# A change to a kernel

A Trainium2 kernel in Tile. Each change is traced through the code before it is run; then its result is given, and at the end why.

## The inputs

From the reference program:

~~~python
D_MODEL = 1024
BATCH = 1
SEQ = 256
DEPTH = 1
CHUNK = 64
Q_BLOCK = 128
EPS = 1e-6
ROPE_THETA = 10000.0
DA_HEADS = 4
DA_HEAD_DIM = 64
DA_V_DIM = 2 * DA_HEAD_DIM
DA_QK_WIDTH = DA_HEADS * 2 * DA_HEAD_DIM
DA_WIDTH = DA_HEADS * DA_V_DIM
HG_HEADS = 4
HG_KEY_DIM = 128
HG_V_DIM = 128
HG_WIDTH = HG_HEADS * HG_KEY_DIM
N_BRANCHES = 2
IN_SPLITS = [DA_QK_WIDTH, DA_QK_WIDTH, DA_WIDTH,
             HG_WIDTH, HG_WIDTH, HG_HEADS * HG_V_DIM, HG_HEADS * HG_V_DIM,
             D_MODEL, D_MODEL]
IN_COLS = sum(IN_SPLITS)
N_EXPERTS = 32
TOP_K = 4
D_EXPERT = D_MODEL
SWIGLU_LIMIT = 7.0
SWIGLU_ALPHA = 1.702
MOE_BLOCK = 256
kernel_name = "hybrid_diffattn_hgrn2_moe_block"
_drawn_inputs = setup_inputs
def setup_inputs(seed: int = 0) -> dict:
    key = jax.random.key(seed)
    ks = jax.random.split(key, 32)
    nrm = lambda k, shape, s: jax.random.normal(k, shape, jnp.float32) * s
    gain = lambda k, shape: 1.0 + 0.05 * jax.random.normal(k, shape, jnp.float32)
    L, D, E = DEPTH, D_MODEL, N_EXPERTS
    return {
        "x": nrm(ks[0], (BATCH, SEQ, D), 1.0),
        "c": nrm(ks[1], (BATCH, D), 1.0),
        "w_mod": nrm(ks[2], (L, D, 6 * D), 0.5 * D ** -0.5),
        "b_mod": nrm(ks[3], (L, 6 * D), 0.02),
        "norm_pre_mix": gain(ks[4], (L, D)),
        "norm_post_mix": gain(ks[5], (L, D)),
        "w_in": nrm(ks[6], (L, D, IN_COLS), D ** -0.5),
        "da_lambda_q1": nrm(ks[7], (L, DA_HEAD_DIM), 0.1),
        "da_lambda_k1": nrm(ks[8], (L, DA_HEAD_DIM), 0.1),
        "da_lambda_q2": nrm(ks[9], (L, DA_HEAD_DIM), 0.1),
        "da_lambda_k2": nrm(ks[10], (L, DA_HEAD_DIM), 0.1),
        "da_subln": gain(ks[11], (L, DA_V_DIM)),
        "hg_lb_logits": nrm(ks[12], (L + 1, HG_WIDTH), 0.1),
        "hg_norm": gain(ks[13], (L, HG_V_DIM)),
        "w_branch_a": nrm(ks[14], (L, DA_WIDTH, D), DA_WIDTH ** -0.5),
        "w_branch_b": nrm(ks[15], (L, HG_HEADS * HG_V_DIM, D), (HG_HEADS * HG_V_DIM) ** -0.5),
        "w_out": nrm(ks[16], (L, D, D), D ** -0.5),
        "norm_pre_ffn": gain(ks[17], (L, D)),
        "norm_post_ffn": gain(ks[18], (L, D)),
        "router_w": nrm(ks[19], (L, D, E), D ** -0.5),
        "router_b": nrm(ks[20], (L, E), 0.01),
        "w_gate_up": nrm(ks[21], (L, E, D, 2 * D_EXPERT), D ** -0.5),
        "b_gate_up": nrm(ks[22], (L, E, 2 * D_EXPERT), 0.02),
        "w_down": nrm(ks[23], (L, E, D_EXPERT, D), D_EXPERT ** -0.5),
        "b_down": nrm(ks[24], (L, E, D), 0.02),
    }
def setup_inputs(seed=0):
    import zlib
    import numpy as np
    out = dict(_drawn_inputs(seed))
    spreads = {}
    factors = {'da_lambda_q1': 2.699,
     'da_lambda_k1': 3.796,
     'da_lambda_q2': 8.0,
     'da_lambda_k2': 7.882,
     'hg_lb_logits': 5.893,
     'norm_post_ffn': 3.997,
     'router_b': 3.634,
     'b_gate_up': 8.0,
     'b_down': 8.0}
    for name, (base, spread) in spreads.items():
        noise = np.random.default_rng([zlib.crc32(name.encode()), seed]).standard_normal(out[name].shape)
        drawn = base * np.exp(spread * noise) if base else spread * noise
        out[name] = __import__('jax').numpy.asarray(drawn.astype(out[name].dtype))
    for name, factor in factors.items():
        out[name] = (out[name] * factor).astype(out[name].dtype)
    return out
~~~

## The kernel

This version passes the check below. Parts that the changes do not touch are left out, as marked.

~~~python
import math
from collections import deque
from contextlib import ExitStack
import numpy as np
import concourse.bass as bass
import concourse.tile as tile
from concourse import mybir
from concourse.masks import make_identity
from concourse._compat import with_exitstack
F32 = mybir.dt.float32
F32R = mybir.dt.float32r
BF16 = mybir.dt.bfloat16
# ... lines 13 to 17 left out
PSUM = bass.MemoryType.PSUM
P = 128
D = 1024
S = 256
KD = D // P
NT = S // P
NE = 32
TOPK = 4
DFF = 1024
H = 4
# ... lines 28 to 31 left out
CH = 64
C = 64
CA = 96
KI = 2
# ... lines 36 to 41 stand in the diff
    nc = tc.nc
    dump = dump or (lambda n, t: None)
    const = ctx.enter_context(tc.tile_pool(name="const", bufs=1, side="left"))
    arena = ctx.enter_context(tc.tile_pool(name="arena", bufs=1, side="left"))
    small = ctx.enter_context(tc.tile_pool(name="small", bufs=4, side="left"))
    lctx = ExitStack()
    late = lctx.enter_context(tc.tile_pool(name="late", bufs=1, side="right"))
    psa = ctx.enter_context(tc.tile_pool(name="psa", bufs=4, space=PSUM))
    psb = ctx.enter_context(tc.tile_pool(name="psb", bufs=2, space=PSUM))
    psc = ctx.enter_context(tc.tile_pool(name="psc", bufs=2, space=PSUM))
    def bank(pool, *shape):
        t = pool.tile([P, 512], F32, name="bank")
        if not shape:
            return t
# ... lines 56 to 62 stand in the diff
            held[i] = piece(i)
        return held[i]
    slots = deque()
    def use(*pieces):
        slots.clear()
        slots.extend(pieces)
    def chunk(src, *shape):
        i = slots.popleft()
        slots.append(i)
        v = part(piece(i), 0, *shape)
        nc.sync.dma_start(v, src)
        return v
    def part(t, off, *shape):
        t = ar(t) if isinstance(t, int) else t
        v = t[:, off : off + int(np.prod(shape))]
        if len(shape) == 2:
            return v.rearrange("p (a b) -> p a b", b=shape[1])
        if len(shape) == 3:
            return v.rearrange("p (a b c) -> p a b c", b=shape[1], c=shape[2])
        return v
    parts = deque((11, 12, 13))
    def split(v, n, m):
        hi = late.tile([P, 2048], F32R, name="hi", bufs=3).rearrange("p (a b) -> p a b", b=m)
        nc.scalar.copy(hi, v)
        lo = piece(parts[0], F32R).rearrange("p (a b) -> p a b", b=m)
        parts.rotate(-1)
# ... lines 89 to 96 left out
    as_rows = lambda ap: ap.rearrange("(r q) -> r q", q=P)
    one_row = lambda ap: ap.rearrange("(o q) -> o q", o=1)
    crow = late.tile([KD, P], F32, name="crow")
    nc.sync.dma_start(crow, as_rows(a["c"]))
    x = const.tile([P, NT, D], F32, name="x")
    nc.sync.dma_start(x, a["x"].rearrange("(t p) d -> p t d", p=P))
    vec = late.tile([P, P], F32, name="vec")
    nc.vector.memset(vec, 0.0)
    nc.scalar.dma_start(vec[32:48], as_rows(a["b_mod"][0 : 2 * D]))
    nc.scalar.dma_start(vec[0:8], as_rows(a["norm_pre_mix"]))
    nc.scalar.dma_start(vec[8:16], as_rows(a["norm_pre_ffn"]))
# ... lines 108 to 139 stand in the diff
    def rot(n, *shape):
        t, off, size, bufs = {"t0": (4, 0, 512, 2), "t1": (4, 1024, 512, 2), "t2": (5, 0, 512, 2), "at": (5, 1024, 256, 2)}[n]
        turn[n] = (turn.get(n, -1) + 1) % bufs
        return part(t, off + size * turn[n], *shape)
    def rstd_of(ss, n, dim):
        v = small.tile([P, 8], F32, name="rs_v")[:, :n]
        r = small.tile([P, 8], F32, name="rs_r")[:, :n]
        nc.vector.tensor_scalar(v, ss, 1.0 / dim, EPS, ALU.mult, ALU.add)
        nc.gpsimd.tensor_tensor(r, v, mhalf[:, :n], ALU.pow)
# ... lines 149 to 164 stand in the diff
    rx = rstd_of(ssx, NT, D)
    for t in range(NT):
        nc.vector.tensor_scalar(xn2[:, t], x[:, t], rx[:, t : t + 1], None, ALU.mult)
    sh1, sc1 = modc[:, 0:8], modc[:, 8:16]
    def mod_loads(h):
        ws = []
        for i in range(KD // 2):
            w = part(piece(slots.popleft()), 0, 2, 2, 512)
# ... lines 173 to 176 left out
    def mod_half(h, ws):
        pm = bank(psb)
        for i, w in enumerate(ws):
            for j in range(4):
                nc.tensor.matmul(pm[32 * j : 32 * j + 32], csx[:, 2 * i + j % 2], w[:, j // 2, j % 2], start=i == 0, stop=i == KD // 2 - 1)
        m = late.tile([P, 512], F32, name="modrow")
        nc.scalar.copy(m, pm)
        ptm = bank(psb, 4, P)
        for i in range(4):
            nc.tensor.transpose(ptm[:, i], m[:, i * P : (i + 1) * P], ident)
        src = ptm.rearrange("p i (m k r) -> p k m i r", m=2, k=2)[..., 0]
        of_half = lambda v: v.rearrange("p (m k) -> p m k", m=2)[:, :, 4 * h : 4 * h + 4]
        nc.vector.tensor_tensor(of_half(modc[:, 0:16]), src[:, 0], of_half(cols[:, 32:48]), ALU.add)
        nc.vector.tensor_tensor(of_half(modc[:, 0:16]), of_half(modc[:, 0:16]), src[:, 1], ALU.add)
        ks = slice(4 * h, 4 * h + 4)
        nc.vector.scalar_tensor_tensor(sa1[:, ks], sc1[:, ks], 1.0, npm[:, ks], ALU.add, ALU.mult)
    def transposed_cols(src, kp, pool):
        ph = bank(pool, 2, S)
        for k in range(2):
            for t in range(NT):
                nc.tensor.transpose(ph[:, k, t * P : (t + 1) * P], src[:, t, (2 * kp + k) * P : (2 * kp + k + 1) * P], ident)
        return ph
    hTh, hTl = (part(piece(i, F32R), 0, KD, S) for i in (14, 15))
    def normed(kp):
        ph = transposed_cols(xn2, kp, psc)
        f = late.tile([P, 512], F32, name="f", bufs=2).rearrange("p (k s) -> p k s", k=2)
        for i in range(2):
            ki = slice(2 * kp + i, 2 * kp + i + 1)
            nc.scalar.activation(hTh[:, 2 * kp + i], ph[:, i], AF.Identity, bias=sh1[:, ki], scale=sa1[:, ki])
            nc.vector.tensor_scalar(f[:, i], ph[:, i], sa1[:, ki], sh1[:, ki], ALU.mult, ALU.add)
        ks = slice(2 * kp, 2 * kp + 2)
# ... lines 208 to 212 left out
    def proj(w):
        pp = [bank(psa) for t in range(NT)]
        for kh, (wh, wl) in enumerate(w):
            for t in range(NT):
                ts = slice(t * P, (t + 1) * P)
# ... lines 218 to 221 left out
    def proj_T(pp, kh, w):
        wh, wl = w
        for h in range(H):
            hs = slice(h * P, (h + 1) * P)
# ... lines 226 to 231 left out
    for kp in (0, 1):
        normed(kp)
    use(8, 9)
    pf, pq = ([bank(psa, 2, S) for hp in range(2)] for i in range(2))
# ... lines 236 to 241 left out
    proj_T(pq, 0, wq)
    for kp in (2, 3):
        normed(kp)
    wf, wq = win_half(4, 1), win_half(3, 1)
# ... lines 246 to 257 stand in the diff
    bb = part(2, 0, 2, DFF)[0:96]
    hb = ar(3).bitcast(BF16)[0:96, 0:DFF]
    for n in range(2):
        ns = slice(n * DFF, (n + 1) * DFF)
        for i in range(3):
            nc.gpsimd.dma_start(bb[32 * i : 32 * i + 32, 0], a["b_gate_up"][:, ns])
        nc.gpsimd.tensor_copy(hb, bb[:, 0])
        nc.gpsimd.tensor_tensor(bb[:, 1], bb[:, 0], hb, ALU.subtract)
        nc.gpsimd.tensor_copy(bgu[0:32, ns], hb[0:32])
        nc.gpsimd.tensor_copy(bgu[32:64, ns], bb[32:64, 1])
# ... lines 268 to 336 stand in the diff
    nc.vector.tensor_scalar(olb, lb, -1.0, 1.0, ALU.mult, ALU.add)
    ft = t4("s0")
    for hp in range(2):
        nc.scalar.activation(ft[:, 2 * hp : 2 * hp + 2], pf[hp], AF.Sigmoid)
# ... lines 341 to 344 left out
    for h in range(H):
        nc.vector.tensor_scalar(ft[:, h], ft[:, h], olb[:, h : h + 1], lb[:, h : h + 1], ALU.mult, ALU.add)
    lf, kk_, reset, G = t4("s2"), t4("s3"), t4("s4"), t4("s5")
# ... lines 348 to 350 left out
    nc.vector.tensor_scalar(kk_, ft, -1.0, 1.0, ALU.mult, ALU.add)
    flat = lambda t: t.rearrange("p h s -> p (h s)")
    nc.vector.tensor_tensor_scan(flat(G), flat(reset), flat(lf), 0.0, ALU.mult, ALU.add)
    eG, qt = t4("s6"), t4("s7")
# ... lines 355 to 357 left out
    nc.scalar.activation(kt, G, AF.Exp, scale=-1.0)
    nc.vector.tensor_tensor(kt, kk_, kt, ALU.mult)
    by_chunk = lambda t: t.rearrange("p h (n c) -> p (h n) c", c=CH)
    nc.vector.tensor_tensor(by_chunk(kd), by_chunk(G)[:, :, CH - 1 : CH].to_broadcast([P, 4 * H, CH]), by_chunk(G), ALU.subtract)
    nc.scalar.activation(kd, kd, AF.Exp)
    nc.vector.tensor_tensor(kd, kk_, kd, ALU.mult)
    def roped(i, dst):
        pp = proj(win(i))
        for t in range(NT):
            t1, t2 = rot("t0", 8, 2, 32), rot("t1", 8, 2, 32)
            p4 = pp[t].rearrange("p (g z r) -> p g z r", g=8, z=2)
            cs = rope[:, 0, t].rearrange("p (z r) -> p z r", z=2)
            sn = rope[:, 1, t].rearrange("p (z r) -> p z r", z=2)
            for z in range(2):
                nc.vector.tensor_tensor(t1[:, :, z], p4[:, :, z], cs[:, z : z + 1].to_broadcast([P, 8, 32]), ALU.mult)
                nc.vector.tensor_tensor(t2[:, :, z], p4[:, :, 1 - z], sn[:, z : z + 1].to_broadcast([P, 8, 32]), ALU.mult)
            r = rot("t2", 512)
            nc.gpsimd.tensor_tensor(r, t1.rearrange("p g z r -> p (g z r)"), t2.rearrange("p g z r -> p (g z r)"), ALU.add)
            pr = bank(psb, H, P)
            for h in range(H):
# ... lines 378 to 390 stand in the diff
        for h in range(H):
            nc.tensor.transpose(pk[:, h], kd[:, h, t * P : (t + 1) * P], ident)
        nc.scalar.copy(kdn[:, t], pk)
    cm = late.tile([P, P], F32, name="cm")
    nc.gpsimd.affine_select(out=cm, in_=ones, pattern=[[1, P]], compare_op=ALU.is_ge, fill=0.0, base=0, channel_multiplier=-1)
    nc.gpsimd.memset(cm[0:CH, CH:P], 0.0)
    cmask = part(5, 1536, H, P).bitcast(I32)
    nc.gpsimd.tensor_copy(cmask, cm[:, None, :].to_broadcast([P, H, P]))
    AT = home("s0", NT, H, P)
    nc.gpsimd.memset(AT, 0.0)
    for t in range(NT):
        pa = bank(psb, H, P)
        for h in range(H):
            sl = slice(t * P, (t + 1) * P)
            nc.tensor.matmul(pa[:, h], kt[:, h, sl], qt[:, h, sl], start=True, stop=True)
        nc.vector.copy_predicated(AT[:, t], cmask, pa)
    St = part(3, 0, 3, H, P)
    eG4 = eG.rearrange("p h (n c) -> p h n c", c=CH)
    for n in range(3):
        pd = bank(psc, H, P)
# ... lines 411 to 414 left out
            nc.vector.tensor_copy(St[:, 0], pd)
        else:
            for h in range(H):
                nc.vector.scalar_tensor_tensor(St[:, n, h], St[:, n - 1, h], eG4[:, h, n, CH - 1 : CH], pd[:, h], ALU.mult, ALU.add)
# ... lines 419 to 430 stand in the diff
                for i in range(2):
                    h = 2 * hp + i
                    nc.tensor.matmul(ps[:, i], qT[64 * m : 64 * m + 64, h, b * P : (b + 1) * P], kT[64 * m : 64 * m + 64, h, 0:nk], start=True, stop=True)
                nc.vector.memset(ps[0:CH, :, nk - CH : nk], NEG)
                nm = small.tile([P, 2], F32, name="nm")
                nc.vector.tensor_reduce(nm, ps, AX.X, ALU.max)
                nc.vector.tensor_scalar(nm, nm, -0.125, None, ALU.mult)
# ... lines 438 to 446 stand in the diff
        for h in range(H):
            nc.vector.scalar_tensor_tensor(ab[:, h], pb[:, h, 1], cf[:, h : h + 1], pb[:, h, 0], ALU.mult, ALU.add)
        an.append(ab)
        den.append(ri)
    def head_rstd(src):
# ... lines 452 to 454 left out
        nc.vector.tensor_reduce(ss, sq5.rearrange("p (h v) -> p h v", h=H), AX.X, ALU.add)
        return rstd_of(ss, H, P)
    sg = home("s2", NT, 512)
    for t, pg in enumerate(proj(win(6))):
        nc.scalar.activation(sg[:, t], pg, AF.Sigmoid)
        nc.vector.tensor_tensor(sg[:, t], pg, sg[:, t], ALU.mult)
    aside(2)
    yb = home("s4", NT, 512)
    for t in range(NT):
        po = bank(psc, H, P)
        for h in range(H):
            hs = slice(h * P, (h + 1) * P)
# ... lines 467 to 472 left out
        for h in range(H):
            hs = slice(h * P, (h + 1) * P)
            nc.vector.scalar_tensor_tensor(yb[:, t, hs], po[:, h], r[:, h : h + 1], sg[:, t, hs], ALU.mult, ALU.mult)
    siga, sigb = xn2, acc
    def gate(i, dst, n):
# ... lines 478 to 484 stand in the diff
        for h in range(H):
            pat = bank(psb, b + 1, P)
            for s in range(b + 1):
                nc.tensor.transpose(pat[:, s], an[b][:, h, s * P : (s + 1) * P], ident)
            at = rot("at", b + 1, P)
            nc.scalar.copy(at, pat)
# ... lines 491 to 493 left out
        for h in range(H):
            nc.vector.tensor_scalar(oo[:, h], po[:, h], den[b][:, h, 0:1], None, ALU.mult)
        r = head_rstd(oo)
# ... lines 497 to 503 stand in the diff
        dst = piece(i, F32R)
        dh, dl = part(dst, 0, H, S), part(dst, 1024, H, S)
        for t in range(NT):
            ts = slice(t * P, (t + 1) * P)
            pr = bank(psb, H, P)
            for h in range(H):
                nc.tensor.transpose(pr[:, h], src[:, t, h * P : (h + 1) * P], ident)
            f = late.tile([P, 512], F32, name="f", bufs=2).rearrange("p (h s) -> p h s", h=H)
            nc.scalar.activation(f, pr, AF.Copy, scale=scale)
# ... lines 513 to 519 stand in the diff
    gate(10, sigb, 1)
    for n in range(2):
        ns = slice(512 * n, 512 * (n + 1))
        wb, wa = [split(chunk(rows(a[w], 0, 4)[:, :, ns], 4, 512), 4, 512) for w in ("w_branch_b", "w_branch_a")]
        for t in range(NT):
            ts = slice(t * P, (t + 1) * P)
            for (wh, wl), (yh, yl), sig in ((wb, yT[0], sigb), (wa, yT[1], siga)):
                pp = bank(psa)
                for h in range(H):
                    mm3(pp, (yh[:, h, ts], yl[:, h, ts]), (wh[:, h], wl[:, h]), h == 0, h == H - 1)
# ... lines 530 to 536 stand in the diff
    for kp in range(KD // 2):
        ph = transposed_cols(mg, kp, psa)
        ks = slice(2 * kp, 2 * kp + 2)
        nc.scalar.copy(mTh[:, ks], ph)
        nc.vector.tensor_tensor(mTl[:, ks], ph, mTh[:, ks].bitcast(F32), ALU.subtract)
    py = [[bank(psa) for n in range(2)] for t in range(NT)]
    for n in range(2):
        wo = [split(chunk(rows(a["w_out"], 512 * kh, 4)[:, :, 512 * n : 512 * (n + 1)], 4, 512), 4, 512) for kh in range(2)]
        for t in range(NT):
            ts = slice(t * P, (t + 1) * P)
# ... lines 547 to 549 left out
    rwm = late.tile([P, KD, NE], F32, name="rwm")
    nc.vector.tensor_tensor(rwm, rw, sa2.unsqueeze(2).to_broadcast([P, KD, NE]), ALU.mult)
    pl = bank(psb, NE)
    for k in range(KD):
# ... lines 554 to 560 stand in the diff
        yz = [late.tile([P, 512], F32, name="f", bufs=2) for n in range(2)]
        for n in range(2):
            nc.scalar.activation(junk(), py[t][n], AF.Square, accum_out=ss2[:, n : n + 1])
            nc.vector.tensor_tensor(yz[n], py[t][n], gw1[:, 512 * n : 512 * (n + 1)], ALU.mult)
        ss1 = small.tile([P, 1], F32, name="ss1")
        nc.vector.tensor_tensor(ss1, ss2[:, 0:1], ss2[:, 1:2], ALU.add)
        r = rstd_of(ss1, 1, D)
        for n in range(2):
# ... lines 569 to 605 stand in the diff
    for t in range(NT):
        pr = bank(psb, NE)
        if t:
# ... lines 609 to 638 stand in the diff
        for t in range(NT):
# ... lines 640 to 660 stand in the diff
        nc.vector.tensor_scalar(u, u, LIMIT, -LIMIT, ALU.min, ALU.max)
        nc.vector.tensor_tensor(s, g, s, ALU.mult)
        nc.vector.scalar_tensor_tensor(s, u, 1.0, s, ALU.add, ALU.mult)
# ... lines 664 to 666 left out
    def gate_up(e, xg, wg, cnt):
        pg, pu, po = bank(psa), bank(psa), bank(psa)
        places = [(pg, 0), (pg, C), (pu, 0), (pu, C)]
        def main(ks):
            for k in ks:
                for q, (pp, r) in enumerate(places):
                    last = nc.tensor.matmul(pp[r : r + C], xg[:, k, :C], wg[k][:, 0, 512 * q : 512 * (q + 1)],
                                            start=False, stop=k == KD - 1, skip_group_check=True)
            return last
        for q, (pp, r) in enumerate(places):
            nc.tensor.matmul(pp[r : r + C], sel[:, e : e + 1].to_broadcast([96, C]), bgu[:, 512 * q : 512 * (q + 1)],
                             start=True, stop=False, skip_group_check=True)
        for kp in range(KD // KI):
            ks = range(KI * kp, KI * kp + KI)
            if kp < KD // KI - 1:
                main(ks)
            with tc.If(cnt > C):
                if kp == 0:
                    for q in range(4):
                        nc.tensor.matmul(halves(po[32 * q : 32 * q + 32]), sel[:, e : e + 1].to_broadcast([96, 32]), quarter(bgu, q),
                                         start=True, stop=False, skip_group_check=True)
                for k in ks:
                    for q in range(4):
                        nc.tensor.matmul(halves(po[32 * q : 32 * q + 32]), xg[:, k, C:CA], quarter(wg[k][:, 0], q),
                                         start=False, stop=k == KD - 1, skip_group_check=True)
        return pg, pu, po, main(ks)
    def transposed(act, at, n):
        pt = bank(psb, n, P)
        for j in range(n):
            last = nc.tensor.transpose(pt[:, j], act[:, j * P : (j + 1) * P], ident)
        nc.scalar.copy(at, pt)
        return last
    def down(at, wd, n0=0):
        py = bank(psb)
        for kk in range(KD):
# ... lines 702 to 710 left out
    def weighted_pair(e, gt):
# ... lines 712 to 715 left out
        def turn():
            pt = bank(psc, 2, S)
            for n in range(2):
                for t in range(NT):
                    last = nc.tensor.transpose(pt[:, n, t * P : (t + 1) * P], gd[:, t, n : n + 2].rearrange("p z c -> p (z c)"), ident)
            nc.scalar.copy(gt, pt)
            return last
        return turn
    def combine_pair(gt, y):
        def part(t, n):
            ns = slice(512 * n, 512 * (n + 1))
            pc = bank(psc)
            last = nc.tensor.matmul(pc, gt[:, n, t * P : (t + 1) * P], y[:, n], start=True, stop=True)
            nc.vector.tensor_tensor(acc[:, t, ns], acc[:, t, ns], pc, ALU.add)
            return last
        return [lambda t=t, n=n: part(t, n) for t in range(NT) for n in range(2)]
    def more(e, so, wd):
# ... lines 733 to 739 left out
        gto = mo.tile([P, S], F32, name="gto", bufs=1)
        nc.scalar.copy(gto, pt)
        py = bank(psb)
        for kk in range(KD):
# ... lines 744 to 748 left out
        nc.scalar.copy(yo, py[:, 0:256])
        for c in range(4):
            pc = bank((psc, psb)[c % 2], NT, 256)
            for t in range(NT):
                nc.tensor.matmul(pc[:, t], gto[32 * c : 32 * c + 32, t * P : (t + 1) * P], yo[32 * c : 32 * c + 32], start=True, stop=True)
            cs = slice(256 * c, 256 * (c + 1))
            nc.vector.tensor_tensor(acc[:, :, cs], acc[:, :, cs], pc, ALU.add)
    def rest_of(e, s0):
        xr = mo.tile([P, KD, EB * CA], F32, name="xg")
        oh = onehot(e, 1, s0, P)
        for kp in range(KD // 2):
            gather(oh, xr, kp)
        wg = [chunk(rows(a["w_gate_up"][e], P * k, 1), 1, 2 * DFF) for k in range(KD)]
        pp = [bank(psa) for q in range(4)]
        for q in range(4):
            nc.tensor.matmul(pp[q], sel[:, e : e + 1].to_broadcast([96, P]), bgu[:, 512 * q : 512 * (q + 1)], start=True, stop=False)
            for k in range(KD):
                nc.tensor.matmul(pp[q], xr[:, k, :P], wg[k][:, 0, 512 * q : 512 * (q + 1)], start=False, stop=k == KD - 1)
        wd = [chunk(rows(a["w_down"][e], 2 * P * i, 2), 2, D) for i in range(4)]
        ar_ = mo.tile([P, 2, 4, P], F32, name="y", bufs=1)
        for h in range(2):
            s = mo.tile([P, 512], F32, name="s", bufs=1)
            transposed(swiglu(pp[h], pp[2 + h], s), ar_[:, h], 4)
        gd = mo.tile([P, NT, 3, C], F32, name="gd", bufs=1)
        gt = mo.tile([P, 2, S], F32, name="gt", bufs=1)
        pt = bank(psc, S)
        for t in range(NT):
            gv = gd[:, t, 0:2].rearrange("p z c -> p (z c)")
            weigh(gv.unsqueeze(1), e, t, s0)
            nc.tensor.transpose(pt[:, t * P : (t + 1) * P], gv, ident)
        nc.scalar.copy(gt[:, 0], pt)
        for n in range(2):
            ns = slice(512 * n, 512 * (n + 1))
            py = bank(psb)
            for kk in range(KD):
                nc.tensor.matmul(py, ar_[:, kk // 4, kk % 4], wd[kk // 2][:, kk % 2, ns], start=kk == 0, stop=kk == KD - 1)
            y = mo.tile([P, 512], F32, name="s", bufs=1)
            nc.scalar.copy(y, py)
            for t in range(NT):
# ... lines 788 to 795 stand in the diff
        j = e % EB
        cnt = nc.values_load(counts[0:1, e : e + 1], engines=[ET.PE, ET.Activation, ET.DVE], min_val=0, max_val=S)
        wg = [chunk(rows(a["w_gate_up"][e], P * k, 1), 1, 2 * DFF) for k in range(KD)]
        pg, pu, po, last = gate_up(e, xg[:, :, j * CA : (j + 1) * CA], wg, cnt)
        act = swiglu(pg, pu, mo.tile([P, 512], F32, name="s", bufs=1))
        if j == 0:
            fill = combine_pair(*pend) if pend is not None else []
# ... lines 803 to 816 stand in the diff
            last = transposed(act, at, 4)
        with tc.issue_after(last.ins):
            for g in fill[-1:]:
                last = g()
        so = mo.tile([P, 256], F32, name="so", bufs=1)
        with tc.If(cnt > C):
            swiglu(po[:, 0:256], po[:, 256:512], so)
        wd = [chunk(rows(a["w_down"][e], 2 * P * i, 2), 2, D) for i in range(4)]
        py = down(at, wd, C * j)
        for n in range(2):
            r = (C * j + C * n) % P
            nc.scalar.copy(y[r : r + C, n], py[r : r + C])
        with tc.If(cnt > C):
            more(e, so, wd)
        if j == EB - 1:
            xg, pend = xgn, (gt, y)
# ... lines 833 to 835 left out
    with tc.If(nc.values_load(counts[0:1, NE : NE + 1], engines=engines, min_val=0, max_val=S) > CA):
        for e in range(NE):
            cnt = nc.values_load(counts[0:1, e : e + 1], engines=engines, min_val=0, max_val=S)
            with tc.If(cnt > CA):
# ... lines 840 to 851 stand in the diff
    pos = np.arange(S, dtype=np.float32)
    inv = np.float32(10000.0) ** (-np.arange(0, 64, 2, dtype=np.float32) / np.float32(64))
    ang = (pos[:, None] * inv[None, :].astype(np.float32)).astype(np.float32)
    cos, sin = np.cos(ang).astype(np.float32), np.sin(ang).astype(np.float32)
    return np.concatenate([cos, cos], axis=1), np.concatenate([-sin, sin], axis=1)
_SHAPES = {
    "x": (S, D), "c": (D,), "w_mod": (D, 6 * D), "b_mod": (6 * D,), "norm_pre_mix": (D,), "norm_post_mix": (D,),
    "w_in": (D, 5632), "da_lambda_q1": (64,), "da_lambda_k1": (64,), "da_lambda_q2": (64,), "da_lambda_k2": (64,),
    "da_subln": (128,), "hg_lb_logits": (D,), "hg_norm": (128,), "w_branch_a": (512, D), "w_branch_b": (512, D),
    "w_out": (D, D), "norm_pre_ffn": (D,), "norm_post_ffn": (D,), "router_w": (D, NE), "router_b": (NE,),
    "w_gate_up": (NE, D, 2 * DFF), "b_gate_up": (NE, 2 * DFF), "w_down": (NE, DFF, D), "b_down": (NE, D),
}
def kernel(**inputs):
# ... lines 865 to 871 left out
    for n, v in host.items():
        arrays[f"in_{n}_dram"] = v
        args[n] = nc.dram_tensor(f"in_{n}_dram", v.shape, mybir.dt.from_np(v.dtype), kind="ExternalInput").ap()
    out = nc.dram_tensor("out_0_dram", (S, D), F32, kind="ExternalOutput").ap()
# ... lines 876 to 878 left out
    return r.results[0]["out_0_dram"].reshape(1, S, D)
~~~

## The check

Each version is built for the chip and then run in the instruction-level simulator with its race detector on. The run must end, and the outputs must be finite and agree with the reference within bounds. A version can fail by a data race, a semaphore race, a deadlock, NaN or inf, wrong values, a read of memory that it has not written, or a refusal by the build. The simulator fills memory that was never written with NaN and refuses most reads of bytes that still belong to an earlier tile. Tile gives a tile its slot at its first write; tiles of one tag take their slots in the order in which the code first writes them, while other ready work may be reordered; a deadlock over slots is found when the kernel is built.

## Change 1, to the kernel above

~~~diff
--- before.py
+++ after.py
@@ -36,6 +36,7 @@
 EB = 2
 BIG = 3.0e38
 NA = 16
+NM = 2
 NEG = float(np.finfo(np.float32).min)
 @with_exitstack
 def kernel_body(ctx, tc, a, out, dump=None):
@@ -56,7 +57,7 @@
         if len(shape) == 2:
             return t[:, : shape[0] * shape[1]].rearrange("p (a b) -> p a b", b=shape[1])
         return t[:, : shape[0]]
-    piece = lambda i, dt=F32: arena.tile([P, 2048], dt, name="piece", tag=f"ar{i}")
+    piece = lambda i, dt=F32: (arena if i < NA else mo).tile([P, 2048], dt, name="piece", tag=f"ar{i}", bufs=1)
     held = {}
     def ar(i):
         if i not in held:
@@ -108,32 +109,36 @@
     nc.scalar.dma_start(vec[16:24], as_rows(a["hg_lb_logits"]))
     nc.scalar.dma_start(vec[24:25], as_rows(a["da_subln"]))
     nc.scalar.dma_start(vec[25:26], as_rows(a["hg_norm"]))
-    nc.scalar.dma_start(vec[48:64], as_rows(a["b_mod"][3 * D : 5 * D]))
+    nc.scalar.dma_start(vec[48:72], as_rows(a["b_mod"][3 * D : 6 * D]))
+    nc.scalar.dma_start(vec[72:80], as_rows(a["b_mod"][2 * D : 3 * D]))
+    nc.scalar.dma_start(vec[80:88], as_rows(a["norm_post_ffn"]))
+    nc.scalar.dma_start(vec[88:96], as_rows(a["norm_post_mix"]))
     ident = const.tile([P, P], F32, name="ident")
     make_identity(nc, ident)
     mhalf = const.tile([P, 8], F32, name="mhalf")
     nc.gpsimd.memset(mhalf, -0.5)
-    ones = const.tile([P, P], F32, name="ones")
+    ones = late.tile([P, P], F32, name="ones")
     nc.gpsimd.memset(ones, 1.0)
-    lower = const.tile([P, P], F32, name="lower")
+    lower = late.tile([P, P], F32, name="lower")
     nc.gpsimd.affine_select(out=lower, in_=ones, pattern=[[1, P]], compare_op=ALU.is_gt, fill=0.0,
                             base=0, channel_multiplier=-1)
     iota = const.tile([P, S + CA], F32, name="iota")
-    nc.gpsimd.iota(iota, pattern=[[1, S + CA]], base=0, channel_multiplier=0, allow_small_or_imprecise_dtypes=True)
+    nc.gpsimd.iota(iota, pattern=[[1, S + CA]], base=1, channel_multiplier=0, allow_small_or_imprecise_dtypes=True)
     xn2 = const.tile([P, NT, D], F32, name="xn2")
     acc = const.tile([P, NT, D], F32, name="acc")
-    gw2 = const.tile([P, D], F32, name="gw2")
+    gw2 = const.tile([P, KD], F32, name="gw2")
+    s2 = late.tile([P, D], F32, name="s2")
     bgu = const.tile([96, 2 * DFF], BF16, name="bgu")
     sel = const.tile([96, NE], BF16, name="sel")
-    cols = const.tile([P, P], F32, name="cols")
+    cols = late.tile([P, P], F32, name="cols")
     modc = const.tile([P, 32], F32, name="modc")
-    sa1 = const.tile([P, KD], F32, name="sa1")
+    sa1 = late.tile([P, KD], F32, name="sa1")
     sa2 = const.tile([P, KD], F32, name="sa2")
     posm = const.tile([P, NT, NE], F32, name="posm")
     gates = const.tile([P, NT, NE], F32, name="gates")
     counts = const.tile([1, NE + 1], I32, name="counts")
     homes = {"s0": (0, 0), "s1": (0, 1024), "s3": (1, 0), "s7": (1, 1024), "s4": (7, 0), "s8": (7, 1024),
-             "s2": (gw2, 0), "s5": (acc[:, 0], 0), "s6": (acc[:, 1], 0)}
+             "s2": (s2, 0), "s5": (acc[:, 0], 0), "s6": (acc[:, 1], 0)}
     home = lambda n, *shape: part(*homes[n], *shape)
     t4 = lambda n: home(n, H, S)
     turn = {}
@@ -149,16 +154,16 @@
         return r
     pt = bank(psb, KD)
     nc.tensor.transpose(pt, crow, ident[0:KD, 0:KD])
-    csil = const.tile([P, KD], F32, name="csil")
+    csil = late.tile([P, KD], F32, name="csil")
     first = nc.scalar.activation(csil, pt, AF.Sigmoid)
     nc.vector.tensor_tensor(csil, pt, csil, ALU.mult)
-    csx = const.tile([P, KD, 32], F32, name="csx")
+    csx = late.tile([P, KD, 32], F32, name="csx")
     nc.vector.tensor_copy(csx, csil.unsqueeze(2).to_broadcast([P, KD, 32]))
     pt = bank(psb, P)
     nc.tensor.transpose(pt, vec, ident)
     nc.vector.tensor_copy(cols, pt)
     npm, npf = cols[:, 0:8], cols[:, 8:16]
-    ssx = const.tile([P, NT], F32, name="ssx")
+    ssx = late.tile([P, NT], F32, name="ssx")
     with tc.issue_after(first.ins):
         for t in range(NT):
             nc.scalar.activation(part(2, t * D, D), x[:, t], AF.Square, accum_out=ssx[:, t : t + 1])
@@ -246,12 +251,12 @@
     lamv = late.tile([P, 4, 64], F32, name="lamv")
     for i, n in enumerate(("da_lambda_q1", "da_lambda_q2", "da_lambda_k1", "da_lambda_k2")):
         nc.sync.dma_start(lamv[:, i], one_row(a[n]).to_broadcast([P, 64]))
-    rope = const.tile([P, 2, NT, 64], F32, name="rope")
+    rope = late.tile([P, 2, NT, 64], F32, name="rope")
     nc.sync.dma_start(rope[:, 0], a["rope_cos"].rearrange("(t p) d -> p t d", p=P))
     nc.sync.dma_start(rope[:, 1], a["rope_sin"].rearrange("(t p) d -> p t d", p=P))
-    rw = const.tile([P, KD, NE], F32, name="rw")
+    rw = late.tile([P, KD, NE], F32, name="rw")
     nc.sync.dma_start(rw, a["router_w"].rearrange("(k p) e -> p k e", p=P))
-    rb = const.tile([P, NE], F32, name="rb")
+    rb = late.tile([P, NE], F32, name="rb")
     nc.sync.dma_start(rb, one_row(a["router_b"]).to_broadcast([P, NE]))
     proj_T(pf, 1, wf)
     proj_T(pq, 1, wq)
@@ -268,69 +273,73 @@
         nc.gpsimd.tensor_copy(hb[64:96], bb[64:96, 1])
         nc.gpsimd.tensor_tensor(bb[64:96, 1], bb[64:96, 1], hb[64:96], ALU.subtract)
         nc.gpsimd.tensor_copy(bgu[64:96, ns], bb[64:96, 1])
-    selr = const.tile([96, NE], F32, name="selr")
+    selr = late.tile([96, NE], F32, name="selr")
     nc.gpsimd.memset(selr, 0.0)
     for i in range(3):
         nc.gpsimd.affine_select(out=selr, in_=selr, pattern=[[-1, NE]], compare_op=ALU.not_equal, fill=1.0,
                                 base=-32 * i, channel_multiplier=1)
     nc.gpsimd.tensor_copy(sel, selr)
-    def vec_sum(c0, rest, biased=False):
+    def vec_sum(c0, rest):
         ga = home("s8", D)
         def step(kk):
-            if kk == 0 and biased:
-                nc.gpsimd.memset(ga, 0.0)
-                nc.gpsimd.dma_start(ga[0:1], one_row(a["b_mod"][c0 : c0 + D]))
             w = chunk(rows(a["w_mod"], kk * 2 * P, 2)[:, :, c0 : c0 + D], 2, D)
             for k in range(2):
-                s = csil[:, 2 * kk + k : 2 * kk + k + 1]
-                if kk + k or biased:
-                    nc.vector.scalar_tensor_tensor(ga, w[:, k], s, ga, ALU.mult, ALU.add)
+                c = csil[:, 2 * kk + k : 2 * kk + k + 1]
+                if kk + k:
+                    nc.vector.scalar_tensor_tensor(ga, w[:, k], c, ga, ALU.mult, ALU.add)
                 else:
-                    nc.vector.tensor_scalar(ga, w[:, k], s, None, ALU.mult)
-        return [lambda kk=kk: step(kk) for kk in range(KD // 2 - 1)] + [lambda: (step(KD // 2 - 1), rest(ga))]
-    def to_cols(dst, bias):
-        def rest(ga):
+                    nc.vector.tensor_scalar(ga, w[:, k], c, None, ALU.mult)
+        def last():
             pc = bank(psb, KD)
             for k in range(KD):
                 nc.tensor.matmul(pc[:, k : k + 1], ga[:, k * P : (k + 1) * P], ones[:, 0:1], start=True, stop=True)
-            nc.vector.tensor_tensor(dst, pc, bias, ALU.add)
-        return rest
-    def to_rows(weight, dst):
-        def rest(ga):
-            nc.gpsimd.dma_start(dst, one_row(a[weight]).to_broadcast([P, D]))
-            for n in range(2):
-                ns = slice(512 * n, 512 * (n + 1))
-                pg = bank(psb)
-                nc.tensor.matmul(pg, ones, ga[:, ns], start=True, stop=True)
-                nc.vector.tensor_tensor(dst[:, ns], pg, dst[:, ns], ALU.mult)
-        return rest
+            rest(pc)
+        return [lambda kk=kk: step(kk) for kk in range(KD // 2)] + [last]
+    def rows_of(v, pool):
+        banks = [bank(pool) for n in range(2)]
+        for k in range(KD):
+            nc.tensor.matmul(banks[k // 4][:, k % 4 * P : (k % 4 + 1) * P], v[:, k : k + 1].to_broadcast([P, P]), ident, start=True, stop=True)
+        return banks
     sh2, sc2 = modc[:, 16:24], modc[:, 24:32]
+    gw1c = late.tile([P, KD], F32, name="gw1c")
     gw1 = home("s4", D)
-    side = deque(vec_sum(3 * D, to_cols(sh2, cols[:, 48:56])) + vec_sum(4 * D, to_cols(sc2, cols[:, 56:64]))
-                 + vec_sum(5 * D, to_rows("norm_post_ffn", gw2), True) + vec_sum(2 * D, to_rows("norm_post_mix", gw1), True))
+    def shift(pc):
+        nc.vector.tensor_tensor(sh2, pc, cols[:, 48:56], ALU.add)
+    def scale(pc):
+        nc.vector.tensor_tensor(sc2, pc, cols[:, 56:64], ALU.add)
+        nc.vector.scalar_tensor_tensor(sa2, sc2, 1.0, npf, ALU.add, ALU.mult)
+    def gate2(pc):
+        nc.vector.tensor_tensor(gw2, pc, cols[:, 64:72], ALU.add)
+        nc.vector.tensor_tensor(gw2, gw2, cols[:, 80:88], ALU.mult)
+    def gate1(pc):
+        nc.vector.tensor_tensor(gw1c, pc, cols[:, 72:80], ALU.add)
+        nc.vector.tensor_tensor(gw1c, gw1c, cols[:, 88:96], ALU.mult)
+        for n, pg in enumerate(rows_of(gw1c, psb)):
+            nc.scalar.copy(gw1[:, 512 * n : 512 * (n + 1)], pg)
+    side = deque(vec_sum(3 * D, shift) + vec_sum(4 * D, scale) + vec_sum(5 * D, gate2) + vec_sum(2 * D, gate1))
     def aside(n):
         for _ in range(min(n, len(side))):
             side.popleft()()
     lamp = late.tile([P, 2, 64], F32, name="lamp")
     nc.vector.tensor_tensor(lamp, lamv[:, 0:2], lamv[:, 2:4], ALU.mult)
-    lams = const.tile([P, 4], F32, name="lams")
+    lams = late.tile([P, 4], F32, name="lams")
     nc.vector.tensor_reduce(lams[:, 0:2], lamp, AX.X, ALU.add)
-    lame = const.tile([P, 4], F32, name="lame")
+    lame = late.tile([P, 4], F32, name="lame")
     nc.scalar.activation(lame[:, 0:2], lams[:, 0:2], AF.Exp)
-    nlam = const.tile([P, 1], F32, name="nlam")
+    nlam = late.tile([P, 1], F32, name="nlam")
     nc.vector.tensor_tensor(nlam, lame[:, 1:2], lame[:, 0:1], ALU.subtract)
     nc.vector.tensor_scalar(nlam, nlam, -LAMBDA_INIT, None, ALU.add)
-    subs = const.tile([P, 1], F32, name="subs")
+    subs = late.tile([P, 1], F32, name="subs")
     nc.vector.tensor_scalar(subs, cols[:, 24:25], 1.0 - LAMBDA_INIT, None, ALU.mult)
-    lbm = const.tile([P, H], F32, name="lbm")
+    lbm = late.tile([P, H], F32, name="lbm")
     nc.vector.tensor_tensor(lbm, cols[:, 16:20], cols[:, 20:24], ALU.max)
-    lbd = const.tile([P, 2, H], F32, name="lbd")
+    lbd = late.tile([P, 2, H], F32, name="lbd")
     nc.vector.tensor_tensor(lbd[:, 0], cols[:, 16:20], lbm, ALU.subtract)
     nc.vector.tensor_tensor(lbd[:, 1], cols[:, 20:24], lbm, ALU.subtract)
-    lbe = const.tile([P, 2, H], F32, name="lbe")
+    lbe = late.tile([P, 2, H], F32, name="lbe")
     nc.scalar.activation(lbe, lbd, AF.Exp)
-    lb = const.tile([P, H], F32, name="lb")
-    olb = const.tile([P, H], F32, name="olb")
+    lb = late.tile([P, H], F32, name="lb")
+    olb = late.tile([P, H], F32, name="olb")
     nc.vector.tensor_tensor(lb, lbe[:, 0], lbe[:, 1], ALU.add)
     nc.vector.reciprocal(lb, lb)
     nc.vector.tensor_tensor(lb, lb, lbe[:, 0], ALU.mult)
@@ -378,13 +387,15 @@
                 nc.tensor.transpose(pr[:, h], r[:, h * P : (h + 1) * P], ident)
             nc.scalar.copy(dst[:, :, t * P : (t + 1) * P], pr)
     qT, kT = t4("s2"), t4("s4")
+    aside(1)
     roped(0, qT)
+    aside(2)
     roped(1, kT)
     aside(2)
     vi = home("s3", NT, 512)
     for t, pp in enumerate(proj(win(5))):
         nc.scalar.copy(vi[:, t], pp)
-    aside(2)
+    aside(3)
     kdn = home("s5", NT, H, P)
     for t in range(NT):
         pk = bank(psb, H, P)
@@ -419,12 +430,12 @@
     va = home("s1", NT, 512)
     for t, pp in enumerate(proj(win(2))):
         nc.scalar.copy(va[:, t], pp)
-    aside(2)
+    aside(3)
     an, den = [], []
     for b in range(NT):
         nk = (b + 1) * P
         pb = part(2, 0, H, 2 * nk).rearrange("p h (m s) -> p h m s", m=2) if b else home("s6", H, 2 * nk).rearrange("p h (m s) -> p h m s", m=2)
-        sm = const.tile([P, H, 2], F32, name=f"sm{b}")
+        sm = late.tile([P, H, 2], F32, name=f"sm{b}")
         for hp in range(2):
             for m in range(2):
                 ps = bank(psb, 2, nk)
@@ -438,9 +449,9 @@
                 for i in range(2):
                     h = 2 * hp + i
                     nc.scalar.activation(pb[:, h, m], ps[:, i], AF.Exp, bias=nm[:, i : i + 1], scale=0.125, accum_out=sm[:, h, m : m + 1])
-        ri = const.tile([P, H, 2], F32, name=f"ri{b}")
+        ri = late.tile([P, H, 2], F32, name=f"ri{b}")
         nc.vector.reciprocal(ri, sm)
-        cf = const.tile([P, H], F32, name=f"cf{b}")
+        cf = late.tile([P, H], F32, name=f"cf{b}")
         nc.vector.tensor_tensor(cf, sm[:, :, 0], ri[:, :, 1], ALU.mult)
         nc.vector.tensor_scalar(cf, cf, nlam, None, ALU.mult)
         ab = home("s5", H, nk) if b else part(3, 1536, H, nk)
@@ -478,7 +489,7 @@
         for t, pp in enumerate(proj(win(i))):
             nc.scalar.activation(dst[:, t, 512 * n : 512 * (n + 1)], pp, AF.Sigmoid)
     gate(7, siga, 0)
-    aside(3)
+    aside(2)
     ya = home("s0", NT, 512)
     for b in range(NT):
         po = bank(psc, H, P)
@@ -497,7 +508,7 @@
         for h in range(H):
             nc.vector.tensor_scalar(ya[:, b, h * P : (h + 1) * P], oo[:, h], r[:, h : h + 1], None, ALU.mult)
     gate(8, siga, 1)
-    aside(3)
+    aside(2)
     slots.remove(6)
     yT = []
     for src, i, scale in ((yb, 1, cols[:, 25:26]), (ya, 6, subs)):
@@ -513,7 +524,7 @@
             nc.scalar.copy(dh[:, :, ts], f)
             nc.vector.tensor_tensor(dl[:, :, ts], f, dh[:, :, ts].bitcast(F32), ALU.subtract)
         yT.append((dh, dl))
-    aside(2)
+    aside(3)
     for i, t in enumerate((0, 2, 3, 4, 5)):
         slots.insert(2 + i, t)
     gate(9, sigb, 0)
@@ -530,7 +541,6 @@
                 nc.vector.tensor_tensor(sig[:, t, ns], pp, sig[:, t, ns], ALU.mult)
             nc.vector.tensor_tensor(siga[:, t, ns], siga[:, t, ns], sigb[:, t, ns], ALU.add)
     mg = siga
-    nc.vector.scalar_tensor_tensor(sa2, sc2, 1.0, npf, ALU.add, ALU.mult)
     slots.insert(2, 1)
     slots.insert(3, 6)
     mTh, mTl = hTh, hTl
@@ -554,7 +564,7 @@
         nc.tensor.matmul(pl, sh2[:, k : k + 1].to_broadcast([P, P]), rw[:, k], start=k == 0, stop=k == KD - 1)
     nc.vector.tensor_tensor(rb, pl, rb, ALU.add)
     junk = lambda: late.tile([P, 512], BF16, name="junk", bufs=2)
-    mask = const.tile([P, NT, NE], F32, name="mask")
+    mask = late.tile([P, NT, NE], F32, name="mask")
     for t in range(NT):
         ss2 = small.tile([P, 2], F32, name="ss2")
         sx = small.tile([P, 2], F32, name="sx")
@@ -569,37 +579,33 @@
             ns = slice(512 * n, 512 * (n + 1))
             nc.vector.scalar_tensor_tensor(x[:, t, ns], yz[n], r, x[:, t, ns], ALU.mult, ALU.add)
             nc.scalar.activation(junk(), x[:, t, ns], AF.Square, accum_out=sx[:, n : n + 1])
+        hT2 = acc[:, t].rearrange("p (k s) -> p k s", k=KD)
+        for n in range(2):
+            ph = bank(psc, 4, P)
+            for k in range(4):
+                nc.tensor.transpose(ph[:, k], x[:, t, (4 * n + k) * P : (4 * n + k + 1) * P], ident)
+            (nc.vector.tensor_copy if n else nc.scalar.copy)(hT2[:, 4 * n : 4 * n + 4], ph)
         sx1 = small.tile([P, 1], F32, name="sx1")
         nc.vector.tensor_tensor(sx1, sx[:, 0:1], sx[:, 1:2], ALU.add)
         r2 = rstd_of(sx1, 1, D)
-        hT2 = acc[:, t].rearrange("p (k s) -> p k s", k=KD)
-        for n in range(2):
-            ns = slice(512 * n, 512 * (n + 1))
-            nc.vector.tensor_scalar(xn2[:, t, ns], x[:, t, ns], r2, None, ALU.mult)
-            ph = bank(psc, 4, P)
-            for k in range(4):
-                nc.tensor.transpose(ph[:, k], xn2[:, t, (4 * n + k) * P : (4 * n + k + 1) * P], ident)
-            if n:
-                nc.vector.tensor_copy(hT2[:, 4 * n : 4 * n + 4], ph)
-            else:
-                nc.scalar.copy(hT2[:, 4 * n : 4 * n + 4], ph)
+        nc.vector.tensor_scalar(xn2[:, t], x[:, t], r2, None, ALU.mult)
         pl = bank(psb, NE)
         for k in range(KD):
             nc.tensor.matmul(pl, hT2[:, k], rwm[:, k], start=k == 0, stop=k == KD - 1)
-        lg = const.tile([P, NE], F32, name=f"lg{t}")
-        nc.vector.tensor_tensor(lg, pl, rb, ALU.add)
-        top = const.tile([P, 8], F32, name=f"top{t}")
+        lg = late.tile([P, NE], F32, name=f"lg{t}")
+        nc.vector.scalar_tensor_tensor(lg, pl, r2, rb, ALU.mult, ALU.add)
+        top = late.tile([P, 8], F32, name=f"top{t}")
         nc.vector.max(top, lg)
-        nv = const.tile([P, 1], F32, name=f"nv{t}")
+        nv = late.tile([P, 1], F32, name=f"nv{t}")
         nc.vector.tensor_scalar(nv, top[:, 0:1], -1.0, None, ALU.mult)
         nc.vector.memset(top[:, TOPK:8], BIG)
-        rep = const.tile([P, NE], F32, name=f"rep{t}")
+        rep = late.tile([P, NE], F32, name=f"rep{t}")
         nc.vector.match_replace(rep, top, lg, -BIG)
         nc.vector.tensor_tensor(mask[:, t], rep, lg, ALU.not_equal)
-        ex = const.tile([P, NE], F32, name=f"ex{t}")
+        ex = late.tile([P, NE], F32, name=f"ex{t}")
         nc.scalar.activation(ex, lg, AF.Exp, bias=nv)
         nc.vector.tensor_tensor(ex, ex, mask[:, t], ALU.mult)
-        gs = const.tile([P, 1], F32, name=f"gs{t}")
+        gs = late.tile([P, 1], F32, name=f"gs{t}")
         nc.vector.tensor_reduce(gs, ex, AX.X, ALU.add)
         nc.vector.reciprocal(gs, gs)
         nc.vector.tensor_scalar(gates[:, t], ex, gs, None, ALU.mult)
@@ -609,30 +615,35 @@
             nc.tensor.matmul(pr, ones, mask[:, 0], start=True, stop=False)
         nc.tensor.matmul(pr, lower, mask[:, t], start=t == 0, stop=True)
         nc.vector.scalar_tensor_tensor(posm[:, t], pr, 1.0, mask[:, t], ALU.add, ALU.mult)
-        nc.vector.tensor_scalar(posm[:, t], posm[:, t], -1.0, None, ALU.add)
     pr = bank(psb, NE)
     for t in range(NT):
         nc.tensor.matmul(pr, ones, mask[:, t], start=t == 0, stop=t == NT - 1)
     nc.vector.tensor_copy(counts[:, 0:NE], pr[0:1])
     nc.vector.tensor_reduce(counts[:, NE : NE + 1], pr[0:1], AX.X, ALU.max)
-    for i, t in enumerate((14, 15, 11, 12, 13)):
+    for i, t in enumerate((14, 15, 11, 12, 13, 7)):
         slots.insert(2 + i, t)
     lctx.close()
     mo = ctx.enter_context(tc.tile_pool(name="mo", bufs=2, side="right", reuse_waits="tile"))
-    bdn = home("s8", D)[0:NE]
-    nc.gpsimd.dma_start(bdn, a["b_down"])
-    def start_acc():
-        gT = mo.tile([NE, S], F32, name="gT", tag="gto", bufs=1)
-        pg = bank(psc, S)
-        for t in range(NT):
-            nc.tensor.transpose(pg[0:NE, t * P : (t + 1) * P], gates[:, t], ident)
-        nc.scalar.copy(gT, pg[0:NE])
-        for t in range(NT):
-            for n in range(2):
-                pc = bank(psc)
-                nc.tensor.matmul(pc, gT[:, t * P : (t + 1) * P], bdn[:, 512 * n : 512 * (n + 1)], start=True, stop=True)
-                nc.vector.tensor_copy(acc[:, t, 512 * n : 512 * (n + 1)], pc)
-        slots.insert(2, 7)
+    for i in range(NM):
+        slots.insert(8 + i, NA + i)
+    nc.gpsimd.memset(acc, 0.0)
+    def down_bias():
+        both = mo.tile([P, KD, EB * CA], F32, name="xg").rearrange("p k c -> p (k c)")[0:NE]
+        bdn, gT = both[:, 0:D], both[:, D : D + S]
+        nc.sync.dma_start(bdn, a["b_down"])
+        def turn():
+            pg = bank(psc, S)
+            for t in range(NT):
+                last = nc.tensor.transpose(pg[0:NE, t * P : (t + 1) * P], gates[:, t], ident)
+            nc.scalar.copy(gT, pg[0:NE])
+            return last
+        def part(t, n):
+            ns = slice(512 * n, 512 * (n + 1))
+            pc = bank(psc)
+            last = nc.tensor.matmul(pc, gT[:, t * P : (t + 1) * P], bdn[:, ns], start=True, stop=True)
+            nc.vector.tensor_tensor(acc[:, t, ns], acc[:, t, ns], pc, ALU.add)
+            return last
+        return [turn] + [lambda t=t, n=n: part(t, n) for t in range(NT) for n in range(2)]
     def onehot(e0, ne, s0, n):
         oh = mo.tile([P, NT, EB, CA], F32, name="oh")
         oh = oh.rearrange("p t e c -> p t (e c)")[:, :, : ne * n].rearrange("p t (e c) -> p t e c", c=n)
@@ -640,21 +651,22 @@
             nc.vector.tensor_tensor(oh[:, t], iota[:, None, s0 : s0 + n].to_broadcast([P, ne, n]),
                                     posm[:, t, e0 : e0 + ne].unsqueeze(2).to_broadcast([P, ne, n]), ALU.is_equal)
         return oh.rearrange("p t e c -> p t (e c)")
-    def gather(oh, xg, kp):
-        n = oh.shape[2]
-        ph = bank(psc, 2, n)
+    def gather(oh, xg, kp, c0=0, c1=None):
+        cs = slice(c0, c1 or oh.shape[2])
+        ph = bank(psc, 2, cs.stop - c0)
         for j in range(2):
             k = 2 * kp + j
             for t in range(NT):
-                last = nc.tensor.matmul(ph[:, j], xn2[:, t, k * P : (k + 1) * P], oh[:, t], start=t == 0, stop=t == NT - 1)
+                last = nc.tensor.matmul(ph[:, j], xn2[:, t, k * P : (k + 1) * P], oh[:, t, cs], start=t == 0, stop=t == NT - 1)
         k = 2 * kp
-        nc.scalar.activation(xg[:, k, :n], ph[:, 0], AF.Identity, bias=sh2[:, k : k + 1], scale=sa2[:, k : k + 1])
-        nc.vector.tensor_scalar(xg[:, k + 1, :n], ph[:, 1], sa2[:, k + 1 : k + 2], sh2[:, k + 1 : k + 2], ALU.mult, ALU.add)
+        nc.scalar.activation(xg[:, k, cs], ph[:, 0], AF.Identity, bias=sh2[:, k : k + 1], scale=sa2[:, k : k + 1])
+        nc.vector.tensor_scalar(xg[:, k + 1, cs], ph[:, 1], sa2[:, k + 1 : k + 2], sh2[:, k + 1 : k + 2], ALU.mult, ALU.add)
         return last
-    def gather_batch(e0):
+    def gather_batch(e0, parts=1):
         xg = mo.tile([P, KD, EB * CA], F32, name="xg")
         oh = onehot(e0, EB, 0, CA)
-        return xg, [lambda kp=kp: gather(oh, xg, kp) for kp in range(KD // 2)]
+        n = EB * CA // parts
+        return xg, [lambda kp=kp, c0=c0: gather(oh, xg, kp, c0, c0 + n) for c0 in range(0, EB * CA, n) for kp in range(KD // 2)]
     def swiglu(g, u, s):
         nc.vector.tensor_scalar(g, g, LIMIT, None, ALU.min)
         nc.scalar.activation(s, g, AF.Sigmoid, scale=ALPHA)
@@ -788,8 +800,8 @@
                 pc = bank(psc)
                 nc.tensor.matmul(pc, gt[:, 0, t * P : (t + 1) * P], y, start=True, stop=True)
                 nc.vector.tensor_tensor(acc[:, t, ns], acc[:, t, ns], pc, ALU.add)
-    xg, todo = gather_batch(0)
-    for g in todo:
+    xg, first = gather_batch(0, EB)
+    for g in first[: KD // 2]:
         g()
     pend = None
     for e in range(NE):
@@ -803,14 +815,17 @@
             gt = mo.tile([P, 2, S], F32, name="gt", bufs=1)
             fill.insert(2, weighted_pair(e, gt))
             y = mo.tile([P, 2, 512], F32, name="y", bufs=1)
-            xgn, todo = gather_batch(e + EB) if e + EB < NE else (None, [])
+            if e == 0:
+                fill += first[KD // 2 :]
+            if e + EB < NE:
+                xgn, todo = gather_batch(e + EB)
+            else:
+                xgn, todo = None, down_bias()
             fill += todo[:1]
         else:
             fill = todo[1:]
         at = mo.tile([P, 4, P], F32, name="actT", bufs=1)
         with tc.issue_after(last.ins):
-            if e == 0:
-                start_acc()
             for g in fill[:-1]:
                 last = g() or last
         with tc.issue_after(last.ins):
@@ -840,12 +855,15 @@
                 rest_of(e, CA)
                 with tc.If(cnt > CA + P):
                     rest_of(e, CA + P)
+    rows2 = rows_of(gw2, psa)
     for t in range(NT):
         sq = mo.tile([P, D], BF16, name="fsq", tag="gt", bufs=1)
         ss = small.tile([P, 1], F32, name="fss")
         nc.scalar.activation(sq, acc[:, t], AF.Square, accum_out=ss)
         r = rstd_of(ss, 1, D)
-        nc.vector.scalar_tensor_tensor(acc[:, t], acc[:, t], r, gw2, ALU.mult, ALU.mult)
+        for n in range(2):
+            ns = slice(512 * n, 512 * (n + 1))
+            nc.vector.scalar_tensor_tensor(acc[:, t, ns], acc[:, t, ns], r, rows2[n], ALU.mult, ALU.mult)
         nc.vector.tensor_tensor(x[:, t], x[:, t], acc[:, t], ALU.add)
         nc.sync.dma_start(out[t * P : (t + 1) * P, :], x[:, t])
 def _rope_tables():
~~~

### Trace

1. The hunks in order.
- `NM = 2`; `piece` takes tags `ar16`, `ar17` from pool `mo`, `bufs=1`.
- `vec` gains rows 64:96: `b_mod[3D:6D]` in 48:72, `b_mod[2D:3D]` in 72:80, two norms in 80:96.
- `ones`, `lower`, `cols`, `sa1`, `csil`, `csx`, `ssx`, `rope`, `rw`, `rb`, `selr`, the lambda, `lb`, softmax and router tiles move from `const` to `late`. `iota` base becomes 1. `gw2` becomes [P, 8]; home `s2` is a new `late` tile.
- `vec_sum` has 5 items per vector; `rows_of` is new; `sa2` is written in `scale`; `gw1` is written in `gate1`.
- The `aside` counts change.
- Router: `hT2` comes from `x`, `r2` is applied in `lg`.
- `posm` loses its `-1`; slot 7 is inserted at once; slots 16 and 17 join; `acc` is set to zero; `down_bias` replaces `start_acc`.
- `gather` takes a column range; the first batch is split per expert.
- The final scale reads `rows2` from `psa`.

2. `vec` and `cols`. Rows: 3072/128 = 24 (48:72), then 8, 8, 8, with no overlap. `cols[:, 64:72]` is `b_mod[5D:6D]`, which `gate2` adds to `vec_sum(5 * D)`. `cols[:, 72:80]` is `b_mod[2D:3D]`, which `gate1` adds to `vec_sum(2 * D)`. The norms 80:88 (`norm_post_ffn`) and 88:96 (`norm_post_mix`) go to `gw2` and `gw1c` as before. Column k, partition p is feature 128k+p, and `pc[p, k]` sums `ga[:, 128k+p]` over partitions, so the layouts match.

3. The `side` queue holds 20 items: shift 0-4, scale 5-9, gate2 10-14, gate1 15-19. Printed calls: 1, 2, 2, 3, 3, 2 (unchanged, before `yb`), 2, 2, 3, total 20. The old printed total was 2+2+2+2+3+3+2 = 16, the old length, so the printed calls alone empty the queue in both versions. Running totals are 1, 3, 5, 8, 11, 13, 15, 17, 20. Item 19 falls in the last `aside(3)`. Does `gw1` in home `s4` overwrite `yb` early? The `yT` loop reads `yb` before that `aside(3)`, as it did for the old last item. `ga` in `s8`: each `last` reads it before the next vector's `kk + k == 0` write, and Tile orders that write after the read. `sa2` (item 9) precedes `rwm`.

4. Does `aside(1)` before `roped(0, qT)` take a slot that is still in use? `step` calls `chunk`, reads `w` twice and keeps nothing. `wf` and `wq` were consumed by `proj_T` earlier in the code, and `win(i)` is called and consumed inside `roped`. No live chunk spans the new calls. `win` itself is left out.

5. `rows_of`. `lhsT[p, m] = v[p, k]`, `rhs = ident`, so `out[m, n] = v[n, k]`: every row holds features 128k..128k+127, in bank k//4 at columns (k%4)·128. Both operands are fp32 in SBUF. Four `start=True` matmuls share a bank. The Trainium skill, "PSUM — Partial Sum Buffer", states that the first-matmul flag clears written-bits and not data; each matmul also has `stop=True` and nothing accumulates, so earlier columns survive. For `gate1` both `psb` slots are taken; `pc` is released once the first `gw1c` add has read it, and that add does not wait on the banks. No slot cycle forms.

6. Are `late` tiles read after `lctx.close()`? The MoE part uses `iota`, `posm`, `gates`, `counts`, `sel`, `bgu`, `ident`, `sh2` (in `modc`), `sa2`, `xn2`, `acc`, `x`, `gw2`, `mhalf`, all in `const`. `ones`, `lower` and `mask` are last read in the `posm` and count matmuls above the close. All 20 `side` items run before it. `weigh`, part of `more` and part of `weighted_pair` are left out.

7. Indices. Old: `posm` = rank for chosen tokens, -1 otherwise, against `iota` 0, 1, .... New: rank+1 or 0, against 1, 2, .... Column c matches rank c in both, and 0 matches no column. `weigh` is left out; a comparison of `iota` with `posm` shifts on both sides.

8. Router. Old logit: (x·r2)·rwm + rb. New: `pl` = x·rwm with tokens on partitions, then `pl * r2 + rb`, with `r2` [P, 1] per token of tile t. One tensor input is in PSUM. `xn2[:, t]` is still written for `gather`. `x[:, t, ns]` is updated for both n before the transposes.

9. Slot 7. Piece 7 holds `s4` (`gw1`, last read in the router loop) and `s8` (`ga`). `bdn` no longer lives there, so its insertion before the expert loop meets no later read of the old tile. The deque grows; each expert holds at most 8+4 chunks as before.

10. Space, per partition. Left: arena 16×8 = 128 KiB; `x`, `xn2`, `acc` 24 KiB; `bgu` 4096 B, `iota` 1408, `ident` 512, `posm`+`gates` 512, other small tiles under 2 KiB: about 160 KiB. The left side loses `gw2` 4 KiB and about 6 KiB of small tiles, and `late` gains the small tiles plus `s2` 4 KiB and `gw1c`, so the first phase is nearly unchanged. `mo`: `xg` 2×6144, `oh` 2×1536, `s` 2048, `y` 4096, `gd` 1536, `gt` 2048, `gto` 1024, `actT` 2048, `so` 1024, `ar16`/`ar17` 16384: 45568 B. With the left side this is about 204 KiB of roughly 208. `yo` and any `more` tiles are left out, so the byte total cannot be formed. Net growth is 16 KiB less about 10 freed.

11. `acc` start. `nc.gpsimd.memset(acc, 0.0)` writes SBUF and follows the `hT2` matmul reads as a tracked write. First add: `combine_pair` at e = 2, or `more` inside `tc.If` at e = 0; both read bytes the memset wrote.

12. First batch. n = 192/2 = 96; `first[0:4]` fills columns 0:96, `first[4:8]` columns 96:192. At e = 0 `gate_up` reads 0:96, written. `fill` = [turn, first[4..7], todo[0]], all issued in e = 0, before e = 1 reads 96:192. Tag `oh` has 2 slots: batch 0 and batch 2 are both live at e = 0, which fits. Tag `xg`: slots A (batch 0), B (batch 2); batch 4 first writes at e = 2 after e = 1's reads of A. Each `ph` is 2×96 columns, one bank.

13. `down_bias`, at e = 30. `both` has 8×192 = 1536 columns; `bdn` 0:1024 and `gT` 1024:1280 are disjoint. Batch 30 holds one `xg` slot; `both` takes the slot of batch 28, last read at e = 29, so the sync DMA waits only on earlier work. `fill` at e = 30 ends with `turn`; e = 31 runs four `part` calls, each returning `last`. Contraction is 32 partitions on both operands. The DMA is fp32 to fp32. `xg` becomes `None` after e = 31 and the loop ends. `rest_of` later takes `xg` slots that are both released.

14. Final scale. `rows2` takes 2 of 4 `psa` banks after the `If` block, and nothing else allocates `psa` afterwards. Each instruction reads `acc` from SBUF, `r` as scalar and one PSUM tensor, [128, 512]. Only VectorE reads those banks.

15. Weighing. No printed line gives a certain fault. The open risk is SBUF space in the `mo` phase (step 10), which would be a build refusal, followed by `mo`-pool chunks inside `If` blocks. The riskiest new access is e = 1 reading `xg` columns 96:192, closed by `fill += first[KD // 2 :]`. The version is expected to pass.

Verdict before the run: it passes the check (chance of passing: 66 in 100).

### Result

The version passed the check.

## Why change 1 passed

A near version deadlocked:

~~~text
DeadlockException: Deadlock detected!
Tile gto_9742 (needed by I-9730, BassTileConditionalBlock from kernel.py::844) is waiting for a slot of tag 'gto' (without tag= or offset=, a tile's tag is its name) of pool 'mo' (bufs=1); all of that tag's slots are held by gT_9666.
Tile so_9927 (needed by I-9928, BassTileConditionalBlock from kernel.py::837) is waiting for a slot of tag 'so' (without tag= or offset=, a tile's tag is its name) of pool 'mo' (bufs=1); all of that tag's slots are held by so_9696.
If the tiles on a line above must be live at the same time, raise bufs= for their tag or give some of them another tag.
  line 894, in kernel: with _tile.TileContext(nc) as tc:
~~~

From that version to this one:

~~~diff
--- before.py
+++ after.py
@@ -629,7 +629,7 @@
     nc.gpsimd.memset(acc, 0.0)
     def down_bias():
-        bdn = mo.tile([P, KD, EB * CA], F32, name="xg").rearrange("p k c -> p (k c)")[0:NE, 0:D]
+        both = mo.tile([P, KD, EB * CA], F32, name="xg").rearrange("p k c -> p (k c)")[0:NE]
+        bdn, gT = both[:, 0:D], both[:, D : D + S]
         nc.sync.dma_start(bdn, a["b_down"])
-        gT = mo.tile([NE, S], F32, name="gT", tag="gto", bufs=1)
         def turn():
             pg = bank(psc, S)
~~~

The tightest place is the lifetime of `gT`. `down_bias()` is called at e = 30, where `e + EB < NE` is false. `fill += todo[:1]` runs `turn`, which writes `gT`, at e = 30; `fill = todo[1:]` runs the four `part` reads at e = 31. Between them stands `with tc.If(cnt > C): more(e, so, wd)` of e = 30, which allocates `gto` with `bufs=1`.

In the near version `gT` had `tag="gto", bufs=1`, so it held the only slot. The message shows it: `gto_9742`, needed by conditional block I-9730, waits for the slot held by `gT_9666`. The reads that release `gT` come later in e = 31 and cannot all run before that block: the four `part` matmuls share the two `psc` slots, and the adds into `acc` that free those slots follow the adds into `acc` in `more`. The wait of `so_9927` on `so_9696` likely follows, since `more` reads `so`. The rule comes from the message: tiles live together need more `bufs` or another tag. The starting kernel also gave `gT` this tag, but `start_acc` wrote and read it in one call, before the first `more`. The deadlock was found at build, so no program existed.

The line `bdn, gT = both[:, 0:D], both[:, D : D + S]` closes it: columns 0:1024 and 1024:1280 of 1536 in an `xg` tile. That tag has two slots; batch 30 holds one, and the other is free after e = 29.

On a chip. No chip run of this version is shown, and a pass in the simulator leaves that open.

The trace in hindsight. Step 13 decided it: the disjoint columns of `both` and the `xg` slot freed at e = 29. It did not name the clash with `gto` in `more` that this placement avoids.

Step 15 misplaced the risk in "The riskiest new access is e = 1 reading `xg` columns 96:192": the near run points to `gT`, live from e = 30 to e = 31.

The build passed, which settles the space doubt of step 10 and the doubt over slots for `mo` chunks inside `If` blocks. Steps 4 (`win`), 6 and 7 (`weigh`, `more`) and 10 (`yo`) rested on left-out lines.

To carry over. When deferred work moves so that a tile is written in one loop trip and read in the next, list every allocation of the same tag between the write and the last read, those inside `tc.If` blocks included, and count the live tiles against `bufs`.
